# A change to a kernel

A Trainium2 kernel in raw Bass. Each change is traced through the code before it is run; then its result is given, and at the end why.

## The inputs

From the reference program:

~~~python
D_MODEL = 1024
BATCH = 1
SEQ = 512
DEPTH = 2
A_HEAD_DIM = 64
A_Q_HEADS = 8
A_KV_HEADS = 2
WINDOW = 128
ROPE_THETA = 10000.0
B_HEADS = 4
B_HEAD_DIM = 128
B_CONV = 4
B_CHUNK = 64
LRU_WIDTH = D_MODEL
LRU_BLOCKS = 4
LRU_CONV = 4
LRU_C = 8.0
D_FF = 4 * D_MODEL
A_Q_W = A_Q_HEADS * A_HEAD_DIM
A_KV_W = A_KV_HEADS * A_HEAD_DIM
B_W = B_HEADS * B_HEAD_DIM
HYB_SPLITS = (A_Q_W, A_KV_W, A_KV_W, 3 * B_W, B_W, B_HEADS, B_HEADS)
HYB_PROJ = A_Q_W + 2 * A_KV_W + 4 * B_W + 2 * B_HEADS
MIX_W = A_Q_W + B_W
N_HYB = (DEPTH + 1) // 2
N_REC = DEPTH // 2
DN_ALPHA = (2 * DEPTH) ** 0.25
DN_BETA = (8 * DEPTH) ** -0.25
LN_EPS = 1e-5
NORM_EPS = 1e-6
HEAD_DIM = 64
A_GROUPS = ((128, 1), (512, 4), (2048, 16))
A_HEADS_PER_GROUP = 4
A_HEADS = A_HEADS_PER_GROUP * len(A_GROUPS)
A_WIDTH = A_HEADS * HEAD_DIM
B_HEADS_2 = D_MODEL // HEAD_DIM
B_WIDTH = B_HEADS_2 * HEAD_DIM
N_A = DEPTH // 2
N_B = DEPTH - N_A
D_FF_2 = 2816
CONV_W = 3
ROPE_DIM = HEAD_DIM // 4
BLK = 128
def setup_inputs(seed=0):
    out = dict(first_inputs(seed))
    for name, value in second_inputs(seed + 1).items():
        if name != "x":
            out[name + "_2"] = value
    return out
def setup_inputs(seed=0):
    import zlib
    import numpy as np
    out = dict(_drawn_inputs(seed))
    spreads = {}
    factors = {'hyb_sinks': 26.336,
     'hyb_a_log': 3.104,
     'hyb_norm_w': 23.337,
     'rec_b_a': 51.386,
     'rec_b_x': 8.0,
     'conv_b_2': 4.932}
    for name, (base, spread) in spreads.items():
        noise = np.random.default_rng([zlib.crc32(name.encode()), seed]).standard_normal(out[name].shape)
        drawn = base * np.exp(spread * noise) if base else spread * noise
        out[name] = __import__('jax').numpy.asarray(drawn.astype(out[name].dtype))
    for name, factor in factors.items():
        out[name] = (out[name] * factor).astype(out[name].dtype)
    return out
~~~

## The kernel

This version passes the check below. Parts that the changes do not touch are left out, as marked.

~~~python
import numpy as np
# ... lines 2 to 7 stand in the diff
ACT = mybir.ActivationFunctionType
ALU = mybir.AluOpType
AXX = mybir.AxisListType.X
T = 512
ALPHA = 4 ** 0.25
# ... lines 13 to 25 left out
SMALL = ["ident", "onesd", "ones", "rot1", "rot2", "causal"]
# ... lines 27 to 29 left out
    at, out = 0, {}
# ... lines 31 to 66 left out
class Signal:
    def __init__(self, sem):
        self.sem, self.n, self.value = sem, 0, {}
    def at(self, key, by=1):
        self.n += by
        self.value[key] = self.n
        return self.sem, by
    def at_all(self, keys):
        self.n += len(keys)
        for key in keys:
            self.value[key] = self.n
        return self.sem, len(keys)
class Lane:
    def __init__(self, e):
        self.e, self.met = e, {}
    def wait_ge(self, signal, key):
        if self.e is COUNT:
            return
        value = signal.value[key]
        if self.met.get(signal, 0) < value:
            self.met[signal] = value
            self.e.wait_ge(signal.sem, value)
class Count:
    def then_inc(self, sem, by):
        return self
# ... lines 92 to 97 left out
def build_program(nc, D):
    with ExitStack() as ctx:
# ... lines 100 to 102 left out
        def signal(name):
            signals.append(Signal(ctx.enter_context(nc.semaphore("s_" + name))))
            return signals[-1]
        WH = sb("WH", [128, NW, 1024], R)
        with nc.sbuf_tensor("WL", [128, NW, 1024], R) as WL:
# ... lines 108 to 110 left out
        with nc.sbuf_tensor("XH", [128, 8, T], R) as XH, nc.sbuf_tensor("XL", [128, 8, T], R) as XL:
            pass
        XF = sb("XF", [128, 16, T])
        Y = sb("Y", [128, 8, T])
        TM = sb("TM", [128, 8, T])
        with nc.sbuf_tensor("H", [128, 32, T], R) as H:
            pass
        AR = sb("AR", [128, 32, T])
        CST = sb("CST", [128, len(SMALL) * 128])
        COL = sb("COL", [128, 256])
# ... lines 121 to 123 left out
        PS = [ctx.enter_context(nc.psum_tensor(f"ps{i}", [128, T], F)) for i in range(8)]
        cst = {n: CST[:, 128 * i:128 * i + 128] for i, n in enumerate(SMALL)}
        ident, ones, onesd = cst["ident"], cst["ones"], cst["onesd"]
        EPS5, EPS6 = COL[:, 254:255], COL[:, 255:256]
        S1, S2, RS = TM[:, 0, :], TM[:, 1, :], TM[:, 2, :]
        XHS, XLS = [XH[:, k, :] for k in range(8)], [XL[:, k, :] for k in range(8)]
        Yf = Y[:, :, :].rearrange("p a b -> p (a b)")
# ... lines 131 to 136 left out
        def c_of(base, at, name, lo=0, hi=128):
            a, k = at[name]
            return base[lo:hi, a:a + k]
        def c0(name, lo=0, hi=128):
            return c_of(Yf, at0, name, lo, hi)
        def c2(name, lo=0, hi=128):
            return c_of(ARf[:, 18 * T:], at2, name, lo, hi)
        def f32(ap):
            return ap.bitcast(F)
        def sl(i):
            return AR[:, i, :]
        def run(steps, n=None):
            while n is None or n > 0:
                if next(steps, "end") == "end":
                    break
                n = None if n is None else n - 1
        PLAN = plan_units()
        UNIT = {}
        for u, (name, at, kb) in enumerate(PLAN):
# ... lines 156 to 163 left out
        def split_hi(act, upto):
            for u in range(act.units, min(upto, len(PLAN))):
                n, s = PLAN[u][2] * 128, u % NW
                act.wait_ge(raw[s], u)
                act.e.activation(WH[:, s, 0:n], RAW[:, s, 0:n], ACT.Copy).then_inc(*w_hi.at(u))
            act.units = max(act.units, min(upto, len(PLAN)))
        def split_lo(dve, upto):
            for u in range(dve.units, min(upto, len(PLAN))):
                n, s = PLAN[u][2] * 128, u % NW
                dve.wait_ge(w_hi, u)
                dve.e.tensor_tensor(WL[:, s, 0:n], RAW[:, s, 0:n], f32(WH[:, s, 0:n]), ALU.subtract).then_inc(*w_lo.at(u))
            dve.units = max(dve.units, min(upto, len(PLAN)))
        def split_for(split, lane, us, i, beside=0):
# ... lines 177 to 179 left out
        def split_last(split, lane, us, m, beside, last=True):
# ... lines 181 to 184 left out
        def claim(pe, b):
            for taken, key in pe.until.pop(b, []):
                pe.wait_ge(taken, key)
# ... lines 188 to 193 left out
        def unit(pe, u, b, xh, xl, ready, fill=None):
            kb = PLAN[u][2]
            claim(pe, b)
            pe.wait_ge(w_lo, u)
            for k in range(kb):
                pe.wait_ge(*ready[k])
                mm = three(pe, PS[b][:, :], u, k, xh[k], xl[k], k == 0, k == kb - 1)
                if k == kb - 1:
                    mm.then_inc(*unit_done.at(u))
                if fill:
                    fill(k)
# ... lines 205 to 217 left out
        def unit_tok(pe, us, banks, ready, strided, fill=None):
            n = len(us)
            slots, w = sorted(u % NW for u in us), 128 * n
            slots = slice(slots[0], slots[-1] + 1, max(slots[-1] - slots[0], 1))
            for b in banks:
                claim(pe, b)
            for u in us:
                pe.wait_ge(w_lo, u)
            for t in range(4):
                c = w * (t % (4 // n))
                out = PS[banks[t * n // 4]][:, c:c + w]
                for k in range(8):
                    tk = slice(t, T, 4) if strided else slice(128 * t, 128 * t + 128)
                    wh = WH[:, slots, 128 * k:128 * k + 128]
                    wl = WL[:, slots, 128 * k:128 * k + 128]
                    pe.wait_ge(*ready[k])
                    pe.e.matmul(out, XH[:, k, tk], wh, start=k == 0, stop=False)
                    pe.e.matmul(out, XL[:, k, tk], wh, start=False, stop=False)
                    mm = pe.e.matmul(out, XH[:, k, tk], wl, start=False, stop=k == 7)
                    if t == 3 and k == 7:
                        mm.then_inc(*unit_done.at_all(us))
                    if fill and k % 2:
                        fill(4 * t + k // 2)
# ... lines 241 to 243 left out
        c_vec, c_cst, c_c0, c_c2 = signal("c_vec"), signal("c_cst"), signal("c_c0"), signal("c_c2")
        eps_set, const_b = signal("eps"), signal("const_b")
        x_hi, x_lo, x_mix, x_norm = signal("x_hi"), signal("x_lo"), signal("x_mix"), signal("x_norm")
        ev_act, ev_dve, act_own, dve_own = signal("ev_act"), signal("ev_dve"), signal("act_own"), signal("dve_own")
# ... lines 248 to 250 left out
        gate_act, gate_dve, gate_pool = signal("gate_act"), signal("gate_dve"), signal("gate_pool")
        cv_act, cv_dve = signal("cv_act"), signal("cv_dve")
        rp_in, rp_rot, rp_sin, rp_cos, rp_out = [signal("rp_" + n) for n in ("in", "rot", "sin", "cos", "out")]
        nm_sq, nm_sum, nm_ln, nm_rs, nm_out = [signal("nm_" + n) for n in ("sq", "sum", "ln", "rs", "out")]
        at_s, at_mx, at_m, at_x, at_r, at_n = [signal("at_" + n) for n in ("s", "mx", "m", "x", "r", "n")]
        at_t, at_e, at_o, at_out = [signal("at_" + n) for n in ("t", "e", "o", "out")]
        d_pe, d_act = [signal(f"d_pe{h}") for h in range(4)], [signal(f"d_act{h}") for h in range(4)]
        d_dve, d_pool = [signal(f"d_dve{h}") for h in range(4)], [signal(f"d_pool{h}") for h in range(4)]
        pe_own, pool_own = signal("pe_own"), signal("pool_own")
# ... lines 260 to 541 left out
        def norm_behind(pe, n):
            def behind(v, k):
                if (v, k) == (0, 1):
                    stats_pe(pe, n, 1, n < 4)
            return behind
        def squares_behind(pe, key):
            def behind(k):
                if k == 7:
                    squares_pe(pe, key)
# ... lines 551 to 579 left out
                dve.e.tensor_tensor(XL[:, m, :], X[:, m, :], f32(XH[:, m, :]), ALU.subtract).then_inc(*x_lo.at(("hyb", m)))
# ... lines 581 to 635 left out
        def rope_pe(pe, key, u, b, dst, rot):
            pe.until[b] = [(rp_in, key)]
            rope_rot_pe(pe, key, dst, rot)
        def rope_rot_pe(pe, key, dst, rot, b=6):
            claim(pe, b)
            pe.wait_ge(rp_in, key)
            pe.e.matmul(PS[b][:, :], rot, dst, start=True, stop=True).then_inc(*rp_rot.at(key))
            pe.until[b] = [(rp_sin, key)]
        def rope_act(act, key, u, b, dst, scale, view=lambda bank: bank):
# ... lines 645 to 649 left out
        def rope_dve(dve, key, dst, sin, tmp):
            dve.wait_ge(rp_rot, key)
            dve.e.tensor_tensor(tmp, PS[6][:, :], sin, ALU.mult).then_inc(*rp_sin.at(key))
            dve.wait_ge(rp_sin, key)
            dve.wait_ge(rp_cos, key)
            dve.e.tensor_tensor(dst, dst, tmp, ALU.add).then_inc(*rp_out.at(key))
# ... lines 656 to 708 left out
        def mlp_act(act, l):
            w1, w2 = UNIT[f"w1_{l}"], UNIT[f"w2_{l}"]
            for what, q in MLP_PARTS:
                o = 16 * (q % 2)
                for m in range(8):
                    if what == "up":
# ... lines 715 to 724 left out
                        act.e.activation(H[:, o + m, :], h, ACT.Copy).then_inc(*h_hi.at((l, q, m)))
# ... lines 726 to 730 left out
        def mlp_dve(dve, l, take):
            w1, w2 = UNIT[f"w1_{l}"], UNIT[f"w2_{l}"]
            for what, q in MLP_PARTS:
                o = 16 * (q % 2)
                for m in range(8):
                    if what == "up":
# ... lines 737 to 741 left out
                        dve.e.tensor_tensor(H[:, o + 8 + m, :], h, f32(H[:, o + m, :]), ALU.subtract).then_inc(*h_lo.at((l, q, m)))
# ... lines 743 to 800 left out
        def ffn_act(act, l, n):
            up = UNIT[f"up_{l}"]
            def finish(q, m):
# ... lines 804 to 810 left out
                act.e.activation(H[:, o + m, :], g, ACT.Copy).then_inc(*h_hi.at((l, "f", q, m)))
            for what, q in FFN_PARTS:
# ... lines 813 to 831 left out
                for m in range(8):
                    split_last(split_hi, act, dn, m, 0, q == 2)
                    if q == 0:
                        act.wait_ge(unit_done, dn[m])
                        act.e.activation(Y[:, m, :], PS[m % 4][:, :], ACT.Copy).then_inc(*ev_act.at(dn[m]))
# ... lines 837 to 839 left out
        def ffn_dve(dve, l, n, take):
# ... lines 841 to 850 left out
            def finish(q, m):
# ... lines 852 to 858 left out
                dve.e.tensor_tensor(H[:, o + 8 + m, :], g, f32(H[:, o + m, :]), ALU.subtract).then_inc(*h_lo.at((l, "f", q, m)))
            for what, q in FFN_PARTS:
                if what == "up":
                    for m in range(PARTS[q]):
                        for s in range(2):
# ... lines 864 to 870 left out
                            dve.e.tensor_tensor(TM[:, 6 + s, :], PS[b][:, :], RS, ALU.mult).then_inc(*f_u.at((l, q, m, s)))
# ... lines 872 to 921 left out
        def mix_y_take_act(act, name):
            us, banks = UNIT[name], OUT_BANKS[name]
            def take(m, v):
                c, b = cols(v), m - 4 if m > 3 else banks[m]
                act.wait_ge(*done_of(us[m], v))
                act.e.activation(Y[:, m, c], PS[b][:, c], ACT.Copy).then_inc(*ev_act.at(y_there(name)(m, v)[1]))
# ... lines 928 to 973 left out
            squares_end_act(act, n)
        QKV, Z, QA = [sl(i) for i in range(12)], [sl(12 + i) for i in range(4)], [sl(16 + i) for i in range(4)]
        KA, VA, GR, BR = sl(20), sl(21), sl(22), sl(23)
        GROW = [sl(24 + i)[32:36, :] for i in range(5)]
# ... lines 978 to 983 stand in the diff
            us, ready = UNIT["hyb"], ready_of("hyb")
            run(beside(pe, us[:2], (0, 1), XHS, XLS, ready))
            pe.until[0] = [(ev_act, us[0])]
            pe.until[1] = [(cv_dve, (("hyb", 0), 0))]
            for i in range(1, 12):
                b = (i + 1) % 4
                unit_or_done(pe, us[i + 1], b, i + 1 < 2, ready)
                pe.until[b] = [(cv_dve, (("hyb", i), 0))]
            pe.wait_ge(c_cst, 0)
            def norm(m):
                b = 4 + m % 2
                claim(pe, b)
                pe.wait_ge(nm_sq, m)
                pe.e.matmul(PS[b][:, :], ones, TM[:, 2 + m % 2, :], start=True, stop=True).then_inc(*nm_sum.at(m))
                pe.until[b] = [(nm_ln, m)]
            for i in range(4):
                b = (13 + i) % 4
                unit(pe, us[13 + i], b, XHS, XLS, ready)
# ... lines 1002 to 1025 stand in the diff
        def hybrid_in_act(act):
            us = UNIT["hyb"]
            act.wait_ge(c_vec, 0)
            act.wait_ge(eps_set, 0)
            split_for(split_hi, act, us, 0, 2)
            act.wait_ge(unit_done, us[0])
            act.e.activation(BR[0:4, :], PS[0][0:4, :], ACT.Sigmoid).then_inc(*gate_act.at("beta"))
            act.e.activation(GROW[0], PS[0][32:36, :], ACT.Identity, bias=vec("dtb", 0, 1, 32, 36)).then_inc(*ev_act.at(us[0]))
            def decay():
                tables(act)
                act.e.activation(COL[32:36, 200:201], vec("alog", 0, 1, 32, 36), ACT.Exp).then_inc(*gate_act.at("exp(a)"))
                yield from softplus_act(act, "g", GROW[0], GROW[0], GROW[1:5], (ev_act, us[0]))
                for _ in range(5):
                    yield
            rows = decay()
            for i in range(12):
                split_for(split_hi, act, us, i + 1, 2)
                w = lambda j, i=i: vec("hcw", 4 * i + j)
                conv_act(act, ("hyb", i), QKV[i], PS[(i + 1) % 4][:, :], w, 4, 0.0, us[i + 1])
                if i < 3:
                    act.wait_ge(cv_dve, (("hyb", i), 0))
                    act.e.activation(QKV[i], QKV[i], ACT.Silu).then_inc(*act_own.at(("silu", i)))
                else:
                    run(rows, 2)
            run(rows)
            for i in range(3, 12):
# ... lines 1052 to 1057 stand in the diff
                if m > 1:
                    act.wait_ge(nm_out, m - 2)
                act.e.activation(rs, PS[4 + m % 2][:, :], ACT.Ln, bias=EPS6).then_inc(*nm_ln.at(m))
                act.wait_ge(nm_ln, m)
                act.e.activation(rs, rs, ACT.Exp, scale=-0.5).then_inc(*nm_rs.at(m))
            def begin(m):
                act.wait_ge(act_own, ("silu", m))
                if m > 1:
                    act.wait_ge(nm_sum, m - 2)
                act.e.activation(TM[:, 2 + m % 2, :], QKV[m], ACT.Square).then_inc(*nm_sq.at(m))
            for i in range(4):
# ... lines 1069 to 1071 left out
                act.e.activation(Z[i], PS[b][:, :], ACT.Copy).then_inc(*ev_act.at(u))
                for m in norms_beside(i)[0]:
                    finish(m)
                for m in norms_beside(i)[1]:
                    begin(m)
            for i in range(5):
                split_for(split_hi, act, us, 17 + i)
                rope_act(act, ("hyb", i), us[17 + i], (17 + i) % 4, QKA[i], 0.125 if i < 4 else 1.0)
# ... lines 1080 to 1085 stand in the diff
            split_for(split_hi, act, us, 22)
            act.wait_ge(unit_done, us[22])
            act.e.activation(VA, PS[2][:, :], ACT.Copy).then_inc(*ev_act.at(us[22]))
            tables(act)
# ... lines 1090 to 1097 stand in the diff
            dve.wait_ge(c_cst, 0)
            split_for(split_lo, dve, us, 0, 2)
            def decay():
                yield from softplus_dve(dve, "g", GROW[0], GROW[0], GROW[1:5])
                dve.wait_ge(gate_act, "exp(a)")
                dve.wait_ge(gate_dve, ("g", "out"))
                dve.e.tensor_scalar(GROW[0], GROW[0], COL[32:36, 200:201], -1.0, ALU.mult, ALU.mult).then_inc(*gate_dve.at("log decay"))
                yield
                dve.wait_ge(gate_dve, "log decay")
                for c, gs in enumerate(CH):
                    dve.e.tensor_tensor_scan(GR[32:36, gs], ones[32:36, :], GROW[0][:, gs], 0.0, ALU.mult, ALU.add).then_inc(*gate_dve.at(("decay", c)))
                    yield
            rows = decay()
            for i in range(12):
                split_for(split_lo, dve, us, i + 1, 2)
                w = lambda j, i=i: vec("hcw", 4 * i + j)
                conv_dve(dve, ("hyb", i), QKV[i], PS[(i + 1) % 4][:, :], w, 4)
                if i >= 3:
# ... lines 1116 to 1121 stand in the diff
                    dve.e.scalar_tensor_tensor(QKV[m], QKV[m], 128 ** -0.5, TM[:, 4 + m % 2, :], ALU.mult, ALU.mult).then_inc(*nm_out.at(m))
                else:
                    dve.e.tensor_tensor(QKV[m], QKV[m], TM[:, 4 + m % 2, :], ALU.mult).then_inc(*nm_out.at(m))
            for i in range(4):
# ... lines 1126 to 1145 stand in the diff
        WIN = [(j, n) for j in range(4) for n in range(4)]
        def win_keys(s):
            _, n = WIN[s]
            return max(n - 1, 0), 128 * (n + 1 - max(n - 1, 0))
        def win_p(s, hp):
            return TM[:, s % 3, 256 * hp:256 * hp + win_keys(s)[1]]
        def win_pt(s, hp, x):
            return TM[:, 3 + s % 2, 256 * hp + 128 * x:256 * hp + 128 * x + 128]
        def win_cols(s, k):
            at = 10 * (s % 3) + 2 * k
            return COL[:, at:at + 2]
        def window_pe(pe):
# ... lines 1158 to 1170 left out
            def turn(s):
                if s:
                    pe.wait_ge(at_e, s - 1)
                else:
                    claim(pe, 6)
                for hp in range(2):
                    pe.wait_ge(at_n, (s, hp))
                    for x in range(win_keys(s)[1] // 128):
                        at = 256 * hp + 128 * x
                        mm = pe.e.transpose(PS[6][:, at:at + 128], win_p(s, hp)[:, 128 * x:128 * x + 128], ident)
                mm.then_inc(*at_t.at(s))
            def out(s):
                j, n = WIN[s]
# ... lines 1184 to 1190 stand in the diff
                for x in range(nk // 128):
                    for hp in range(2):
                        lo = 64 * hp
                        mm = pe.e.matmul(PS[7][lo:lo + 64, 128 * n:128 * n + 128], VA[:, 128 * (k0 + x) + lo:128 * (k0 + x) + lo + 64],
# ... lines 1195 to 1204 left out
        def window_dve(dve):
            for i in range(len(WIN) + 3):
# ... lines 1207 to 1220 left out
                    dve.wait_ge(at_mx, i)
                    dve.e.scalar_tensor_tensor(win_cols(i, 1), sinks, -1.0, win_cols(i, 0), ALU.mult, ALU.min).then_inc(*at_m.at(i))
                    dve.wait_ge(at_m, i)
                    dve.e.tensor_tensor(win_cols(i, 3), sinks, win_cols(i, 1), ALU.add).then_inc(*at_m.at((i, "sinks")))
# ... lines 1225 to 1231 stand in the diff
                if 0 <= i - 1 < len(WIN):
                    s = i - 1
                    act.wait_ge(at_r, (s, "1/l"))
                    for hp in range(2):
                        act.e.activation(win_p(s, hp), win_p(s, hp), ACT.Copy, scale=win_cols(s, 4)[:, hp:hp + 1]).then_inc(*at_n.at((s, hp)))
                if 0 <= i - 2 < len(WIN):
# ... lines 1238 to 1242 left out
                    act.e.activation(TM[:, 3 + s % 2, :].rearrange("p (a b) -> p a b", a=2)[:, :, 0:nk],
                                     PS[6][:, :].rearrange("p (a b) -> p a b", a=2)[:, :, 0:nk], ACT.Copy).then_inc(*at_e.at(s))
                if i < len(WIN):
# ... lines 1246 to 1248 left out
                    act.e.activation(win_cols(i, 3), win_cols(i, 3), ACT.Exp)
                    for hp in range(2):
                        act.e.activation(win_p(i, hp), PS[4 + hp][:, 0:win_keys(i)[1]], ACT.Exp, bias=win_cols(i, 1)[:, hp:hp + 1],
                                         accum_out=win_cols(i, 2)[:, hp:hp + 1]).then_inc(*at_x.at((i, hp)))
# ... lines 1253 to 1259 stand in the diff
        bgcol = COL[:, 64:80].rearrange("p (c h) -> p c h", c=4)
        spare = [sl(24 + i) for i in range(8)] + [TM[:, 5, :], TM[:, 6, :], TM[:, 7, :], Y[:, 7, :]]
        def by4(t):
            return t.rearrange("p (c i) -> p c i", c=4)
# ... lines 1264 to 1279 left out
        def delta_pe(pe, h):
            P, Q, K, V, a_, c_, d_, e_, f_ = delta_tiles(h)
            did, dve, act, pool = d_pe[h], d_dve[h], d_act[h], d_pool[h]
            def four(key, a, b):
                for gs in CH:
                    mm = pe.e.matmul(P[:, gs], a[:, gs], b[:, gs], start=True, stop=True)
                mm.then_inc(*did.at(key))
            def turn(key, a):
                for gs in CH:
                    mm = pe.e.transpose(P[:, gs], a[:, gs], ident)
                mm.then_inc(*did.at(key))
            def halves(key, a, b):
                for c in range(4):
                    for lo in (0, 64):
                        mm = pe.e.matmul(P[lo:lo + 64, 64 * c:64 * c + 64], a(c, lo), b(c, lo), start=True, stop=True)
                mm.then_inc(*did.at(key))
            def block(t, half=0):
                return lambda c, lo: t[lo:lo + 64, 256 * half + 64 * c:256 * half + 64 * c + 64]
# ... lines 1298 to 1308 stand in the diff
            yield
            pe.wait_ge(dve, "qk")
            four("kk", K, a_)
            yield
            pe.wait_ge(dve, "at")
# ... lines 1314 to 1319 left out
            halves("tf", block(e_, 1), lambda c, lo: ident[lo:lo + 64, lo:lo + 64])
# ... lines 1321 to 1369 left out
            pe.e.matmul(P, ones, a_, start=True, stop=True).then_inc(*did.at("n"))
            pe.until[h] = [(act, "ln")]
            yield
        def delta_act(act, h):
            P, Q, K, V, a_, c_, d_, e_, f_ = delta_tiles(h)
# ... lines 1375 to 1377 left out
            act.e.activation(c_, P, ACT.Exp).then_inc(*did.at("eg"))
            act.e.activation(gl, P[:, 127:T:128], ACT.Exp).then_inc(*did.at("gl"))
            act.e.activation(kt, kt, ACT.Exp).then_inc(*did.at("kt"))
            act.wait_ge(dve, "dm")
            act.e.activation(d_, d_, ACT.Exp).then_inc(*did.at("dc"))
# ... lines 1383 to 1387 left out
            act.e.activation(K, P, ACT.Copy).then_inc(*did.at("kc"))
# ... lines 1389 to 1391 left out
            act.e.activation(blocks(e_), P[:, 0:256], ACT.Copy).then_inc(*did.at("Tt0"))
# ... lines 1393 to 1406 left out
            act.e.activation(c_, P, ACT.Ln, bias=EPS6, scale=1.0 / 128).then_inc(*did.at("ln"))
            act.wait_ge(did, "ln")
            act.e.activation(c_, c_, ACT.Exp, scale=-0.5).then_inc(*did.at("rs"))
            yield
            act.wait_ge(pool, "y")
            act.e.activation(XH[:, 4 + h, :], e_, ACT.Copy).then_inc(*x_hi.at(("hwo", 4 + h)))
        def delta_dve(dve, h):
            P, Q, K, V, a_, c_, d_, e_, f_ = delta_tiles(h)
# ... lines 1415 to 1418 left out
            dve.e.tensor_tensor(by4(d_), by4(P), along(gcol, h), ALU.subtract).then_inc(*did.at("d0"))
# ... lines 1420 to 1423 left out
            dve.e.tensor_tensor(a_, K, P, ALU.mult).then_inc(*did.at("kb"))
# ... lines 1425 to 1427 left out
            dve.e.tensor_tensor(d_, P, d_, ALU.mult).then_inc(*did.at("qk"))
# ... lines 1429 to 1431 left out
            dve.e.tensor_tensor(c_, P, e_, ALU.mult).then_inc(*did.at("at"))
# ... lines 1433 to 1435 left out
            dve.e.tensor_tensor(by4(V), by4(P), along(bcol, h), ALU.mult).then_inc(*did.at("vb"))
# ... lines 1437 to 1442 left out
            dve.e.tensor_tensor(by64(blocks(e_, 1)), c0("idc")[:, None, :].broadcast_to([128, 4, 64]), by64(blocks(a_, 1)),
                                ALU.subtract).then_inc(*did.at("T0"))
            yield
            yield
            for lv in range(1, 6):
                dve.wait_ge(pe, ("y", lv))
                dve.e.tensor_tensor(by64(blocks(a_)), by64(P[:, 0:256]), level(lv), ALU.mult).then_inc(*did.at(("y", lv)))
# ... lines 1450 to 1455 left out
                dve.e.tensor_tensor(blocks(e_), blocks(e_), P[:, 0:256], ALU.subtract).then_inc(*did.at(("Tt", lv)))
# ... lines 1457 to 1459 left out
                dve.e.tensor_tensor(blocks(e_, 1), blocks(e_, 1), P[:, 0:256], ALU.subtract).then_inc(*did.at(("T", lv)))
                yield
            dve.wait_ge(pe, ("y", 6))
            dve.e.tensor_copy(a_[64:128, 0:256], P[64:128, 0:256]).then_inc(*did.at(("y", 6)))
# ... lines 1464 to 1466 left out
            dve.e.tensor_scalar(by4(f_[0:64, :])[:, :, 64:128], by64(P[0:64, 0:256]), -1.0, None, ALU.mult).then_inc(*did.at(("T", 6)))
            yield
            dve.wait_ge(pe, "w")
            dve.e.tensor_scalar(c_, P, -1.0, None, ALU.mult).then_inc(*did.at("nw"))
            yield
            for c, gs in enumerate(CH):
                so, sn, vn = delta_state(a_, c)
                dve.wait_ge(pe, ("u", c))
                dve.e.tensor_copy(vn, P[:, 0:128]).then_inc(*did.at(("v", c)))
                yield
                dve.wait_ge(pe, ("o", c))
                if c == 0:
                    dve.e.tensor_copy(sn, P[:, 128:256]).then_inc(*did.at(("S", c)))
                elif c < 3:
                    dve.wait_ge(act, "gl")
                    dve.wait_ge(did, ("S", c - 1))
                    dve.e.scalar_tensor_tensor(sn, so, gl[:, c:c + 1], P[:, 128:256], ALU.mult, ALU.add).then_inc(*did.at(("S", c)))
                dve.e.tensor_copy(Q[:, gs], P[:, 256:384]).then_inc(*did.at(("oc", c)))
# ... lines 1485 to 1489 left out
            dve.wait_ge(x_hi, ("hwo", 4 + h))
            dve.e.tensor_tensor(XL[:, 4 + h, :], e_, f32(XH[:, 4 + h, :]), ALU.subtract).then_inc(*x_lo.at(("hwo", 4 + h)))
        def delta_pool(pool, h):
            P, Q, K, V, a_, c_, d_, e_, f_ = delta_tiles(h)
# ... lines 1494 to 1496 left out
            pool.e.tensor_tensor(by4(d_), by4(d_), each(c0("mi")), ALU.mult).then_inc(*did.at("m1"))
            pool.wait_ge(did, "m1")
            pool.e.tensor_tensor(by4(e_), by4(d_), each(c0("ms")), ALU.mult).then_inc(*did.at("m2"))
# ... lines 1500 to 1534 left out
        def hybrid_mix_pe(pe):
            ahead = beside(pe, UNIT["hwo"][:3], OUT_BANKS["hwo"], XHS, XLS, ready_of("hwo"))
            def go(n):
                for hp in range(2):
                    pe.until.setdefault(4 + hp, [(at_x, (15, hp))])
                pe.until.setdefault(6, [(at_e, 15)])
                run(ahead, n)
            pe.wait_ge(act_own, "slide")
            pe.wait_ge(rp_out, ("hyb", 4))
# ... lines 1544 to 1550 stand in the diff
                          lambda n: split_hi(act, UNIT["hwo"][0] + AHEAD))
        def hybrid_mix_dve(dve):
            dve.wait_ge(gate_dve, "beta*g columns")
            hybrid_rounds([delta_dve(dve, h) for h in range(4)], window_dve(dve),
                          lambda n: split_lo(dve, UNIT["hwo"][0] + AHEAD))
        def hybrid_mix_pool(pool):
# ... lines 1557 to 1559 left out
            pool.wait_ge(gate_dve, "beta*g columns")
            pool.wait_ge(act_own, ("z", 3))
# ... lines 1562 to 1570 left out
        def recurrent_pe(pe):
# ... lines 1572 to 1578 left out
            for half in range(2):
                for which in range(2):
                    u = rwg[2 * half + which]
                    pe.wait_ge(w_lo, u)
                    for mo in range(4):
# ... lines 1584 to 1591 left out
                        else:
                            mm.then_inc(*pe_own.at(("gate", which, m)))
# ... lines 1594 to 1598 left out
        def recurrent_act(act):
# ... lines 1600 to 1609 left out
            for half in range(2):
                for which in range(2):
                    u = rwg[2 * half + which]
                    split_hi(act, u + AHEAD)
                    for mo in range(4):
# ... lines 1615 to 1617 left out
                        else:
                            act.wait_ge(pe_own, ("gate", which, m))
# ... lines 1620 to 1622 left out
            def gate(m):
                split_hi(act, rin[8 + m] + AHEAD)
                act.wait_ge(unit_done, rin[8 + m])
                act.e.activation(GA[m], PS[m % 4][:, :], ACT.Copy).then_inc(*ev_act.at(rin[8 + m]))
            def decay(m):
# ... lines 1628 to 1631 left out
                act.e.activation(RA[m], RA[m], ACT.Exp, scale=NL[:, m:m + 1]).then_inc(*r_a.at(m))
# ... lines 1633 to 1651 left out
            for i in range(8):
                act.wait_ge(r_y if i < GATED_ON_POOL else dve_own, ("gated", i))
                act.e.activation(XH[:, i, :], XR[i], ACT.Copy).then_inc(*x_hi.at(("rwo", i)))
# ... lines 1655 to 1657 left out
        def x_split_act(act, m):
            act.wait_ge(cv_dve, (("rec", m), 0))
            act.e.activation(H[:, 16 + m, :], XR[m], ACT.Copy).then_inc(*x_hi.at(("gate", m)))
        def x_split_dve(dve, m):
            dve.wait_ge(x_hi, ("gate", m))
            dve.e.tensor_tensor(H[:, 24 + m, :], XR[m], f32(H[:, 16 + m, :]), ALU.subtract).then_inc(*g_x.at(m))
        def recurrent_dve(dve):
            rin, rwg = UNIT["rin"], UNIT["rwg"]
            dve.e.tensor_scalar(COL[:, 8:16], vec("lam", 0, 8), -1.0, None, ALU.mult).then_inc(*gate_dve.at("-lam"))
# ... lines 1667 to 1680 left out
            def decay(m):
# ... lines 1682 to 1686 left out
            def gated(m):
                if m >= GATED_ON_POOL:
                    dve.wait_ge(r_g, m)
                    dve.wait_ge(r_h, m)
                    dve.e.tensor_tensor(XR[m], XR[m], GA[m], ALU.mult).then_inc(*dve_own.at(("gated", m)))
# ... lines 1692 to 1701 left out
            for i in range(9):
                m = i - 1
                if 0 <= m:
                    dve.wait_ge(x_hi, ("rwo", m))
                    dve.e.tensor_tensor(XL[:, m, :], XR[m], f32(XH[:, m, :]), ALU.subtract).then_inc(*x_lo.at(("rwo", m)))
# ... lines 1707 to 1808 left out
        def dil_steps_pe(pe):
            pe.wait_ge(act_own, "masks")
# ... lines 1811 to 1860 left out
        def dilated_in_pe(pe):
# ... lines 1862 to 1865 left out
            def fill(i, k):
                if (i, k) == (4, 1):
                    squares_pe(pe, "ln")
                if k in {3: (), 4: (2, 4, 6), 5: (1, 4)}.get(i, (3,)) and rope_mid:
                    rope_rot_pe(pe, *rope_mid.pop(0))
                if (i, k) == (7, 6):
                    norm_columns_pe(pe)
                if k == 5 and i >= 14:
                    turn_values_pe(pe, i - 12)
                if i >= 5:
                    run(steps, 1)
# ... lines 1877 to 1901 left out
        def turn_values_pe(pe, jb):
# ... lines 1903 to 1905 left out
            for n in range(4):
                gs = slice(128 * n, 128 * n + 128)
# ... lines 1908 to 1996 left out
        def dilated_in_dve(dve):
            us0, sin = UNIT["qkv"], c2("sin")
# ... lines 1999 to 2245 left out
        def fox_in_pe(pe):
# ... lines 2247 to 2253 left out
            for i, (us, banks, what, jb) in enumerate(KVF_UNITS):
                fill = (lambda k: run(steps, 1)) if i > 2 else None
# ... lines 2256 to 2362 left out
                dve.e.tensor_copy(PIECE[:, i, :], CR).then_inc(*gate_dve.at(("piece", i)))
                dve.wait_ge(gate_dve, ("piece", i))
                if i < 2:
                    dve.e.tensor_tensor(CR, CR, PIECE[:, i, :], ALU.subtract).then_inc(*gate_dve.at(("rest", i)))
                    dve.wait_ge(gate_dve, ("rest", i))
        def fox_in_dve(dve):
# ... lines 2369 to 2374 left out
            for m in range(8):
                dve.wait_ge(x_hi, ("kvf", m))
                dve.e.tensor_tensor(XL[:, m, :], GAINED[m], f32(XH[:, m, :]), ALU.subtract).then_inc(*x_lo.at(("kvf", m)))
# ... lines 2378 to 2392 left out
        def fox_in_pool(pool):
            pool.wait_ge(unit_done, UNIT["dn6_0"][-1])
            pool.e.memset(ONEB, 1.0).then_inc(*pool_own.at("ones"))
            for i in range(3):
                pool.wait_ge(gate_dve, ("piece", i))
# ... lines 2398 to 2400 left out
        def fox_mix_pe(pe):
# ... lines 2402 to 2406 left out
            for u, b, jb in zip(us, OUT_BANKS["wob"], (6, 7, None)):
                claim(pe, b)
                pe.wait_ge(w_lo, u)
                for k in range(6):
                    pe.wait_ge(x_lo, ("wob", k))
# ... lines 2412 to 2415 left out
            for k in (6, 7):
                for u, b in zip(us, OUT_BANKS["wob"]):
                    pe.wait_ge(x_lo, ("wob", k))
# ... lines 2419 to 2610 left out
def shape_constants():
# ... lines 2612 to 2630 left out
    def tables(half, theta):
        inv = (f(theta) ** (-np.arange(half, dtype=f) / f(half))).astype(f)
        ang = (np.arange(T, dtype=f)[:, None] * inv[None, :]).astype(f)
        cos, sin = np.ones((64, T), f), np.zeros((64, T), f)
# ... lines 2635 to 2647 left out
    row, col = idx[:, None] % 64, np.arange(64)[None, :]
    lv = []
    for l in range(6):
        j, i = (row, col) if l == 0 else (col, row)
        b = 1 << l
        lv.append(((i // (2 * b) == j // (2 * b)) & (i // b % 2 == 1) & (j // b % 2 == 0)).astype(f))
    lv = np.concatenate(lv, 1)
    idc = (row == col).astype(f)
    sel = np.zeros((128, 4, 128), f)
    sel2 = np.zeros((128, 2, 128), f)
# ... lines 2658 to 2663 stand in the diff
    cos, sin = tables(8, 500000.0)
    c2 = dict(cos=cos, sin=sin, dil1=dil1, dil3=dil3, sel2=sel2.reshape(128, -1))
    return small, *(np.ascontiguousarray(np.concatenate([c[n] for n, _ in parts], 1), dtype=f)
                    for c, parts in ((c0, C0), (c2, C2)))
def kernel(**inputs):
    import numpy as _np
    import concourse.bacc as _bacc
    from concourse import mybir as _mybir
    from concourse.bass_utils import run_bass_kernel_spmd as _run
    I = {k: _np.asarray(v) for k, v in inputs.items()}
    f = _np.float32
    def units(w, kb=8):
        K, N = w.shape
# ... lines 2677 to 2720 left out
    def at(v, lo):
        out = _np.zeros((128, 1), f)
        out[lo:lo + v.shape[0], 0] = v
        return out
    V = dict(
# ... lines 2726 to 2744 left out
~~~

## The check

Each version is built for the chip and then run in the instruction-level simulator with its race detector on. The run must end, and the outputs must be finite and agree with the reference within bounds. A version can fail by a data race, a semaphore race, a deadlock, NaN or inf, wrong values, a read of memory that it has not written, or a refusal by the build. The simulator fills memory that was never written with NaN and refuses most reads of bytes that still belong to an earlier tile.

## Change 1, to the kernel above

~~~diff
--- before.py
+++ after.py
@@ -2,6 +2,7 @@
 import concourse.bass as bass
 from concourse import mybir
 from contextlib import ExitStack
+from itertools import chain
 F = mybir.dt.float32
 R = mybir.dt.float32r
 B16 = mybir.dt.bfloat16
@@ -978,6 +979,11 @@
         CH = [slice(128 * c, 128 * c + 128) for c in range(4)]
         QKA = QA + [KA]
         slide = c0("cos").bitcast(B16)[:, 0:256]
+        PIECES = Yf[:, 2560:3072].bitcast(B16)
+        GP, BP, PICK = PIECES[:, 0:512], PIECES[:, 512:1024], Yf[:, 3072:3328].bitcast(B16)
+        GREST, GPIECE = GROW[1], GROW[2].bitcast(B16)[:, 0:512]
+        BREST, BPIECE = sl(25)[0:4, :], sl(26)[0:4, :].bitcast(B16)[:, 0:512]
+        hyb_pieces = signal("hyb_pieces")
         def norms_beside(i):
             return [m for m in (2 * i - 2, 2 * i - 1) if 0 <= m < 8], [m for m in (2 * i, 2 * i + 1) if m < 8]
         def hybrid_in_pe(pe):
@@ -1002,24 +1008,34 @@
                 pe.until[b] = [(ev_act, us[13 + i])]
                 for m in norms_beside(i)[0]:
                     norm(m)
+            def columns():
+                claim(pe, 6)
+                claim(pe, 7)
+                pe.wait_ge(gate_dve, ("decay", 3))
+                pe.wait_ge(gate_act, "beta")
+                for c, gs in enumerate(CH):
+                    pe.e.matmul(PS[6][:, 4 * c:4 * c + 4], GR[32:36, gs], ident[32:36, 32:36], start=True, stop=True)
+                    mm = pe.e.matmul(PS[7][:, 4 * c:4 * c + 4], BR[0:4, gs], ident[0:4, 0:4], start=True, stop=True)
+                mm.then_inc(*pe_own.at("columns"))
+                pe.until[6], pe.until[7] = [(gate_dve, "g columns")], [(gate_dve, "columns")]
+            def rotate(i):
+                rope_rot_pe(pe, ("hyb", i), QKA[i], cst["rot1"])
+            def behind(i):
+                def fill(k):
+                    if k == 3 and i:
+                        rotate(i - 1)
+                    if k == 3 and i == 0:
+                        columns()
+                return fill
             for i in range(5):
                 b = (17 + i) % 4
-                unit(pe, us[17 + i], b, XHS, XLS, ready)
-                rope_pe(pe, ("hyb", i), us[17 + i], b, QKA[i], cst["rot1"])
+                unit(pe, us[17 + i], b, XHS, XLS, ready, behind(i))
+                pe.until[b] = [(rp_in, ("hyb", i))]
                 if i == 0:
                     for m in norms_beside(4)[0]:
                         norm(m)
-            unit_tok(pe, us[22:], (2,), ready, False)
+            unit_tok(pe, us[22:], (2,), ready, False, lambda k: rotate(4) if k == 5 else None)
             pe.until[2] = [(ev_act, us[22])]
-            claim(pe, 0)
-            claim(pe, 1)
-            pe.wait_ge(gate_dve, ("decay", 3))
-            pe.wait_ge(gate_act, "beta")
-            for c, gs in enumerate(CH):
-                pe.e.matmul(PS[0][:, 4 * c:4 * c + 4], GR[32:36, gs], ident[32:36, 32:36], start=True, stop=True)
-                mm = pe.e.matmul(PS[1][:, 4 * c:4 * c + 4], BR[0:4, gs], ident[0:4, 0:4], start=True, stop=True)
-            mm.then_inc(*pe_own.at("columns"))
-            pe.until[0] = pe.until[1] = [(gate_dve, "columns")]
         def unit_or_done(pe, u, b, done, ready):
             if not done:
                 unit(pe, u, b, XHS, XLS, ready)
@@ -1052,6 +1068,8 @@
                 act.wait_ge(cv_dve, (("hyb", i), 0))
                 act.e.activation(QKV[i], QKV[i], ACT.Silu).then_inc(*act_own.at(("silu", i)))
             tables(act)
+            act.wait_ge(c_c0, 0)
+            act.e.activation(PICK, c0("sel"), ACT.Copy).then_inc(*act_own.at("pick"))
             def finish(m):
                 rs = TM[:, 4 + m % 2, :]
                 act.wait_ge(nm_sum, m)
@@ -1080,6 +1098,9 @@
                 if i == 0:
                     for m in norms_beside(4)[0]:
                         finish(m)
+                if i == 1:
+                    act.wait_ge(gate_dve, "g columns")
+                    act.e.activation(COL[:, 64:80], COL[:, 32:48], ACT.Exp).then_inc(*gate_act.at("columns"))
             for i in range(4):
                 act.wait_ge(ev_act, us[13 + i])
                 act.e.activation(Z[i], Z[i], ACT.Silu).then_inc(*act_own.at(("z", i)))
@@ -1090,8 +1111,6 @@
             act.wait_ge(rp_out, ("hyb", 4))
             act.wait_ge(rp_cos, ("hyb", 4))
             act.e.activation(slide, c0("slide"), ACT.Copy).then_inc(*act_own.at("slide"))
-            act.wait_ge(gate_dve, "g columns")
-            act.e.activation(COL[:, 64:80], COL[:, 32:48], ACT.Exp).then_inc(*gate_act.at("columns"))
         def hybrid_in_dve(dve):
             us = UNIT["hyb"]
             dve.wait_ge(c_vec, 0)
@@ -1116,6 +1135,27 @@
                     run(rows, 2)
             run(rows)
             dve.wait_ge(c_c0, 0)
+            def pieces(key, out, at, row, rest, piece, ready):
+                p0, p1, p2 = at
+                dve.wait_ge(pool_own, "no pieces")
+                dve.wait_ge(*ready)
+                dve.e.tensor_copy(out[p0:p0 + 4, :], row).then_inc(*dve_own.at((key, "piece 0")))
+                yield
+                dve.wait_ge(dve_own, (key, "piece 0"))
+                dve.e.tensor_tensor(rest, row, out[p0:p0 + 4, :], ALU.subtract).then_inc(*dve_own.at((key, "rest 0")))
+                yield
+                dve.wait_ge(dve_own, (key, "rest 0"))
+                dve.e.tensor_copy(piece, rest).then_inc(*dve_own.at((key, "piece 1")))
+                dve.e.tensor_copy(out[p1:p1 + 4, :], rest).then_inc(*dve_own.at((key, "moved")))
+                yield
+                dve.wait_ge(dve_own, (key, "moved"))
+                dve.e.tensor_tensor(rest, rest, piece, ALU.subtract).then_inc(*dve_own.at((key, "rest 1")))
+                yield
+                dve.wait_ge(dve_own, (key, "rest 1"))
+                dve.e.tensor_copy(out[p2:p2 + 4, :], rest).then_inc(*hyb_pieces.at(key))
+                yield
+            cut = chain(pieces("b", BP, (0, 32, 64), BR[0:4, :], BREST, BPIECE, (gate_act, "beta")),
+                        pieces("g", GP, (32, 0, 64), GR[32:36, :], GREST, GPIECE, (gate_dve, ("decay", 3))))
             def finish(m):
                 dve.wait_ge(nm_rs, m)
                 if m < 4:
@@ -1126,20 +1166,26 @@
                 split_for(split_lo, dve, us, 13 + i)
                 for m in norms_beside(i)[0]:
                     finish(m)
+                run(cut, 3)
+            run(cut)
             for i in range(5):
                 split_for(split_lo, dve, us, 17 + i)
-                rope_dve(dve, ("hyb", i), QKA[i], c0("sin"), TM[:, 6 + i % 2, :])
+                if i:
+                    rope_dve(dve, ("hyb", i - 1), QKA[i - 1], c0("sin"), TM[:, 6 + (i - 1) % 2, :])
                 if i == 0:
+                    dve.wait_ge(pe_own, "columns")
+                    dve.e.tensor_copy(COL[:, 32:48], PS[6][:, 0:16]).then_inc(*gate_dve.at("g columns"))
+                    dve.e.tensor_copy(COL[:, 48:64], PS[7][:, 0:16]).then_inc(*gate_dve.at("columns"))
                     for m in norms_beside(4)[0]:
                         finish(m)
+                if i == 2:
+                    dve.wait_ge(gate_act, "columns")
+                    dve.wait_ge(gate_dve, "columns")
+                    dve.e.tensor_tensor(COL[:, 64:80], COL[:, 64:80], COL[:, 48:64], ALU.mult).then_inc(*gate_dve.at("beta*g columns"))
             split_for(split_lo, dve, us, 22)
-            dve.wait_ge(pe_own, "columns")
-            dve.e.tensor_copy(COL[:, 32:48], PS[0][:, 0:16]).then_inc(*gate_dve.at("g columns"))
-            dve.e.tensor_copy(COL[:, 48:64], PS[1][:, 0:16]).then_inc(*gate_dve.at("columns"))
-            dve.wait_ge(gate_act, "columns")
-            dve.wait_ge(gate_dve, "columns")
-            dve.e.tensor_tensor(COL[:, 64:80], COL[:, 64:80], COL[:, 48:64], ALU.mult).then_inc(*gate_dve.at("beta*g columns"))
+            rope_dve(dve, ("hyb", 4), QKA[4], c0("sin"), TM[:, 6, :])
         def hybrid_in_pool(pool):
+            pool.e.memset(Yf[:, 2560:3072], 0.0).then_inc(*pool_own.at("no pieces"))
             pool.wait_ge(c_c0, 0)
             for i in range(5):
                 rope_pool(pool, ("hyb", i), QKA[i], c0("cos"))
@@ -1184,7 +1230,7 @@
                 k0, nk = win_keys(s)
                 if n == 0:
                     if j:
-                        pe.wait_ge(x_lo, ("hwo", j - 1))
+                        pe.wait_ge(at_out, j - 1)
                     else:
                         claim(pe, 7)
                 pe.wait_ge(at_e, s)
@@ -1225,7 +1271,7 @@
                 if 0 <= i - 3 and WIN[i - 3][1] == 3:
                     j = WIN[i - 3][0]
                     dve.wait_ge(x_hi, ("hwo", j))
-                    dve.e.tensor_tensor(XL[:, j, :], PS[7][:, :], f32(XH[:, j, :]), ALU.subtract).then_inc(*x_lo.at(("hwo", j)))
+                    dve.e.tensor_tensor(XL[:, j, :], QA[j], f32(XH[:, j, :]), ALU.subtract).then_inc(*x_lo.at(("hwo", j)))
                 yield
         def window_act(act):
             for i in range(len(WIN) + 3):
@@ -1253,7 +1299,9 @@
                 if 0 <= i - 3 and WIN[i - 3][1] == 3:
                     j = WIN[i - 3][0]
                     act.wait_ge(at_o, i - 3)
-                    act.e.activation(XH[:, j, :], PS[7][:, :], ACT.Copy).then_inc(*x_hi.at(("hwo", j)))
+                    act.e.activation(QA[j], PS[7][:, :], ACT.Copy).then_inc(*at_out.at(j))
+                    act.wait_ge(at_out, j)
+                    act.e.activation(XH[:, j, :], QA[j], ACT.Copy).then_inc(*x_hi.at(("hwo", j)))
                 yield
         gcol = COL[:, 32:48].rearrange("p (c h) -> p c h", c=4)
         bcol = COL[:, 48:64].rearrange("p (c h) -> p c h", c=4)
@@ -1298,11 +1346,12 @@
             def decays(c, lo):
                 return c_[lo:lo + 64, 128 * c + lo:128 * c + lo + 64]
             claim(pe, h)
-            pe.wait_ge(gate_dve, ("decay", 3))
-            pe.e.matmul(P, c0("sel", 32, 36)[:, 128 * h:128 * h + 128], GR[32:36, :], start=True, stop=True).then_inc(*did.at("g"))
+            pe.wait_ge(act_own, "pick")
+            pe.wait_ge(hyb_pieces, "g")
+            pe.e.matmul(P, PICK[:, 128 * h:128 * h + 128], GP, start=True, stop=True).then_inc(*did.at("g"))
             yield
             pe.wait_ge(act, "gl")
-            pe.e.matmul(P, c0("sel", 0, 4)[:, 128 * h:128 * h + 128], BR[0:4, :], start=True, stop=True).then_inc(*did.at("b"))
+            pe.e.matmul(P, PICK[:, 128 * h:128 * h + 128], BP, start=True, stop=True).then_inc(*did.at("b"))
             yield
             pe.wait_ge(dve, "kb")
             four("kq", K, Q)
@@ -1544,7 +1593,7 @@
             pe.wait_ge(ev_act, UNIT["hyb"][22])
             pe.wait_ge(nm_out, 7)
             hybrid_rounds([delta_pe(pe, h) for h in range(4)], window_pe(pe), go)
-            pe.until[7] = [(x_lo, ("hwo", 3))]
+            pe.until[7] = [(at_out, 3)]
             return ahead
         def hybrid_mix_act(act):
             hybrid_rounds([delta_act(act, h) for h in range(4)], window_act(act),
@@ -2658,6 +2707,7 @@
     for h in range(4):
         sel[h, h, :] = 1
         sel[32 + h, h, :] = 1
+        sel[64 + h, h, :] = 1
         sel2[h, h // 2, 64 * (h % 2):64 * (h % 2) + 64] = 1
     cos, sin = tables(32, 10000.0)
     c0 = dict(cos=cos, sin=sin, mi=mi, ms=ms, lv=lv, idc=idc, sel=sel.reshape(128, -1), slide=slide)
~~~

### Trace

1. Hunks in order.
- Import: `chain` from itertools.
- Names: `PIECES` = `Yf[:, 2560:3072]` as bf16, giving `GP` and `BP` (512 each). `PICK` = `Yf[:, 3072:3328]` as bf16. Scratch rows sit in `sl(25)` and `sl(26)` at partitions 0:4 and 32:36. New semaphore `hyb_pieces`.
- `hybrid_in_pe`: the column transposes move into unit 17, banks 6 and 7. Each rotation moves into the next unit's fill, bank 6.
- `hybrid_in_act`: `PICK` copy; the exp of COL 64:80 moves to i == 1.
- `hybrid_in_dve`: `pieces`, `cut`; `rope_dve` runs one trip late; column copies move to i == 0 and the product to i == 2.
- `hybrid_in_pool`: memset of `Yf[:, 2560:3072]`.
- Window: PS[7] is evacuated into `QA[j]`; `at_out` replaces `x_lo` as the release.
- `delta_pe`: "g" and "b" become bf16 matmuls with K = 128.
- `hybrid_mix_pe`: `until[7]` names `at_out` 3. Constants: `sel` gains rows 64+h.

2. Do the new Y bytes collide with the constants? The c0 dict holds cos 512, sin 512, mi 128, ms 128 (both broadcast over four chunks), lv 6*64 = 384, idc 64, sel 512, and slide 256 (it is copied into 256 columns). The sum is 2496, below 2560. PIECES fills Y[5], PICK half of Y[6], and `spare` takes Y[7]. `delta_tiles` is left out; five tiles for four heads is 20, and `spare` has 12, so eight others lie on lines not shown. Whether any is Y[5] or Y[6] is not visible; even then the matmuls of other heads would matter. No printed line puts one there.

3. Is every byte of GP, BP and PICK written before the read? The memset covers 512 fp32 = 1024 bf16 columns on 128 partitions. The pieces overwrite rows 0:4, 32:36, 64:68. `dve.wait_ge(pool_own, "no pieces")` orders them after it. PE waits `hyb_pieces` "g". The chain runs b first (value 1), then g (value 2), so that wait covers both. PICK is one Copy of all 512 `sel` columns after `c_c0`, and PE waits `act_own` "pick".

4. Are the values right? GP holds piece 0 at row 32, piece 1 at 0, piece 2 at 64; `sel` has ones at h, 32+h, 64+h in head h's columns, and zero elsewhere. The matmul sums three bf16 pieces in fp32, 24 bits in all. BP has 0, 32, 64 and gives the same. `sel` has head h's ones in all three row groups, so the row order is harmless.

5. Are the piece steps ordered on DVE? The Trainium skill's VectorE page says that DRAIN does not make a same-engine read-after-write safe. "rest 0" waits "piece 0"; the two copies wait "rest 0"; the in-place subtraction waits "moved", which is a later count than "piece 1"; the last copy waits "rest 1". Each read has its wait.

6. Could two inputs in different quadrants hang? For b, `row` and `out[0:4]` start at 0, as do BREST and BPIECE. For g, GR and `out[32:36]` start at 32, as do GREST and GPIECE. The moves to rows 0, 32, 64 are one-input copies. The hang condition of that page needs two inputs, so it is not met.

7. Scratch reuse: the g pieces wait for ("decay", 3), after softplus is finished with GROW[1:5]. The b scratch is at partitions 0:4 of `sl(25)` and `sl(26)`, different bytes. The delta tiles over `sl(24..31)` are first written by DVE after matmul "g", which follows `hyb_pieces`, or by Pool behind that.

8. Does `cut` finish? Each generator yields 5 times, 10 in total. `run(cut, 3)` four times makes 12 calls; `run` breaks on "end". The trailing `run(cut)` is harmless.

9. Columns at unit 17, k == 3. PE waits decay 3 and beta, both issued long before DVE reaches trip 0. Banks 6 and 7 have no earlier holder in this phase. PS[6] takes GR (row group 32) and PS[7] takes BR (row group 0), so two row tiles never share a bank, and unit 17's open group sits in bank 1. DVE copies out after `pe_own` "columns", on the last matmul; matmuls complete in order. rotate(0) claims 6 with "g columns".

10. Rotation cycle, first trip. PE in unit 18, k == 3: claims 6, waits `rp_in` 0. ACT gave that after unit 17, then does finish(6), finish(7). These need `nm_sum` 6 and 7 (PE issues them right after unit 17) and `nm_out` 4 and 5 (DVE, Z loop trip 3). DVE trip 0 copies columns, then finish(6), finish(7). DVE trip 1 splits, then `rope_dve` 0 waits `rp_rot` 0. It moves.

11. Middle trip, unit 19: rotate(1) needs `rp_sin` 0 (DVE trip 1) and `rp_in` 1 (ACT trip 1). ACT then waits "g columns", issued in DVE trip 0, and makes `gate_act` "columns". DVE trip 2 does rope 1, then waits for it. No cycle.

12. Last: unit 21 holds rotate(3), needing `rp_sin` 2 from DVE trip 3. `unit_tok` calls fill with 4*t + k//2 on odd k; the value 5 occurs once, at t = 1, k = 3. rotate(4) then needs `rp_sin` 3 (DVE trip 4) and `rp_in` 4 (ACT after unit 21). Does `split_lo` in front of `rope_dve` need a unit that waits for that rope? The body of `split_for` is left out. The split in front of rope 4 serves a unit later than 22, whose slot needs an earlier unit done; unit 21 does not depend on rope 4. Unit 22 is the one that holds rotate(4), and needing it done would have to mean reading further ahead than NW slots.

13. Banks for delta: until[0] is `rp_in` 3, until[1] `rp_in` 4, until[2] `ev_act` us[22], until[3] `rp_in` 2. The removed claims of 0 and 1 on "columns" go with banks no longer used there. `turn(0)` claims 6 on `rp_sin` 4; window `out(0)` claims 7 on "columns".

14. Rope temporaries: TM[:, 6 + (i-1) % 2], and rope 4 in TM[6], the same parity as before; the norms use TM 2 to 5. "slide" overwrites cos only after `rp_out` 4 and `rp_cos` 4.

15. Window: ACT waits `at_o`, writes QA[j] from PS[7], increments `at_out`, waits it, writes XH. Is QA[j] still being read? Scores of all four windows of pair j are issued on PE before `out` of window 4j+3, whose completion is awaited. DVE waits `x_hi`, which comes after `at_out`, and reads QA[j] from SBUF. PE's next start=True in bank 7 waits `at_out` j-1, the only reader now. Whether later phases reuse `at_out` with integer keys is left out; a reused key would raise the waited value and stall.

16. Operand rules: PE reads bf16 on both sides and writes fp32. Pool touches SBUF only. Later Y[5] and Y[6] writes by `mix_y_take_act` wait for the `woa` or `wob` units, whose inputs follow every delta head.

17. No fault was found on printed lines. The riskiest new access is PE's 128-row read of GP and BP, closed by `pe.wait_ge(hyb_pieces, "g")` behind the "no pieces" wait. What remains open are hidden uses of Y[5], Y[6] and `at_out`. The forecast is a pass.

Verdict before the run: it passes the check (chance of passing: 82 in 100).

### Result

The version passed the check. It also gave the right result on a Trainium2 chip.

## Why change 1 passed

A near version failed with a data race:

~~~text
PsumBankConflict: PSUM bank conflict (core 0): PE WRITE(ps7) and the earlier PE WRITE(ps7) both use PSUM bank 7, partitions 0-31, and nothing orders them: the earlier instruction is PE instruction #427 and engine PE is only synchronized with PE instructions through #388. PSUM collision: two Tensor Engine matmuls from different row tiles (stationary operands at SBUF partitions 32 and 0, tiling mode 32x128) write the same PSUM bank quadrant (partitions 0-127 and 0-127) without ordering. The PE array runs different row tiles of one tiling mode concurrently; on trn2 this is NRT error 1004 (PSUM_COLLISION) at 4 or more fp32 columns per matmul and silently wrong sums at 1-2 columns.
[cut]
~~~

From that version to this one:

~~~diff
--- before.py
+++ after.py
@@ -1010,12 +1010,13 @@
                     norm(m)
             def columns():
+                claim(pe, 6)
                 claim(pe, 7)
                 pe.wait_ge(gate_dve, ("decay", 3))
                 pe.wait_ge(gate_act, "beta")
                 for c, gs in enumerate(CH):
-                    pe.e.matmul(PS[7][:, 4 * c:4 * c + 4], GR[32:36, gs], ident[32:36, 32:36], start=True, stop=True)
-                    mm = pe.e.matmul(PS[7][:, 16 + 4 * c:20 + 4 * c], BR[0:4, gs], ident[0:4, 0:4], start=True, stop=True)
+                    pe.e.matmul(PS[6][:, 4 * c:4 * c + 4], GR[32:36, gs], ident[32:36, 32:36], start=True, stop=True)
+                    mm = pe.e.matmul(PS[7][:, 4 * c:4 * c + 4], BR[0:4, gs], ident[0:4, 0:4], start=True, stop=True)
                 mm.then_inc(*pe_own.at("columns"))
-                pe.until[7] = [(gate_dve, "columns")]
+                pe.until[6], pe.until[7] = [(gate_dve, "g columns")], [(gate_dve, "columns")]
             def rotate(i):
                 rope_rot_pe(pe, ("hyb", i), QKA[i], cst["rot1"])
@@ -1174,5 +1175,6 @@
                 if i == 0:
                     dve.wait_ge(pe_own, "columns")
-                    dve.e.tensor_copy(COL[:, 32:64], PS[7][:, 0:32]).then_inc(*gate_dve.at_all(("g columns", "columns")))
+                    dve.e.tensor_copy(COL[:, 32:48], PS[6][:, 0:16]).then_inc(*gate_dve.at("g columns"))
+                    dve.e.tensor_copy(COL[:, 48:64], PS[7][:, 0:16]).then_inc(*gate_dve.at("columns"))
                     for m in norms_beside(4)[0]:
                         finish(m)
~~~

The place that breaks most easily is `columns()`. It issues, back to back and with no wait between, matmuls whose stationary operands start at partition 32 (`GR[32:36, gs]`) and partition 0 (`BR[0:4, gs]`).

The near version sent both to PS[7], at columns 0:16 and 16:32. Its message names PE writes to ps7 from "SBUF partitions 32 and 0". Disjoint columns did not help. The rule comes from the message and from the Trainium skill's PSUM page: different row tiles of one tiling mode must not write one bank and quadrant at the same time, and TensorE queue order does not separate them. Each matmul has 4 fp32 columns, the count at which both give error 1004. The near version's effect on a chip is not run.

Here the lines `PS[6][:, 4 * c:4 * c + 4], GR[32:36, gs]` and `PS[7][:, 4 * c:4 * c + 4], BR[0:4, gs]` give each row tile its own bank, as PS[0] and PS[1] did in the passing kernel.

Bank 6 also serves the rotations. `claim(pe, 6)` with `[(gate_dve, "g columns")]` makes rotate(0) wait until DVE has copied out GR's columns. `claim(pe, 7)` before `out(0)` waits for "columns".

The trace in hindsight. Step 9 decided it: it gave the row groups 32 and 0 and placed them in PS[6] and PS[7], the very split the near version lacked. Step 17 nevertheless ranked the GP/BP read as the riskiest.

Step 8 is false in "makes 12 calls". The fourth `run(cut, 3)` takes item 10, gets "end" on call 11 and breaks, so those four runs make 11 calls; its conclusion stands.

Steps 2, 7, 12, 15 and 16 leaned on left-out lines: `delta_tiles`, the first delta writes, `split_for`, later `at_out` keys and later Y writes. The pass shows that none of these doubts broke the tested run; it does not show the hidden lines themselves.

To carry over. When small matmuls with stationary operands at different start partitions are moved to new PSUM banks, check that row tiles of one tiling mode do not write the same bank and quadrant without a wait or an explicit drain between them, and that the next user of each bank claims it on the matching evacuation.
